# A change to a kernel

A Trainium2 kernel in raw Bass. Each change is traced through the code before it is run; then its result is given, and at the end why.

## The inputs

From the reference program:

~~~python
D_MODEL = 1024
BATCH = 1
SEQ = 512
DEPTH = 1
DEC_BATCH = 1
DEC_SEQ = 32
PAST_LEN = 512
CHUNK = 64
Q_BLOCK = 128
EPS = 1e-6
NEG = -1e30
H_A = 8
DK_A = 64
DV_A = 2 * DK_A
H_B = 8
DK_B = 64
DV_B = 64
N_BUCKETS = 32
MAX_DIST = 128
N_BRANCH = 2
N_KEYS = 128
N_EXPERTS = N_KEYS * N_KEYS
PEER_HEADS = 8
PEER_TOPK = 16
D_QUERY = 256
PEER_BLOCK = 256
QA_W = H_A * 2 * DK_A
KA_W = H_A * 2 * DK_A
VA_W = H_A * DV_A
QB_W = H_B * DK_B
KB_W = H_B * DK_B
VB_W = H_B * DV_B
F_W = H_B
G_W = N_BRANCH * D_MODEL
PROJ_WIDTH = QA_W + KA_W + VA_W + QB_W + KB_W + VB_W + F_W + G_W
kernel_name = "diff_fox_peer_streaming_encoder_step"
_drawn_inputs = setup_inputs
def setup_inputs(seed: int = 0) -> dict:
    key = jax.random.key(seed)
    ks = jax.random.split(key, 26)
    f32 = jnp.float32
    def nrm(k, shape, scale):
        return jax.random.normal(k, shape, f32) * scale
    return {
        "x_prompt": nrm(ks[0], (BATCH, SEQ, D_MODEL), 1.0),
        "x_sample": nrm(ks[1], (DEC_BATCH, DEC_SEQ, D_MODEL), 1.0),
        "cache_a_k": nrm(ks[2], (DEPTH, DEC_BATCH, PAST_LEN, H_A, 2, DK_A), 1.0),
        "cache_a_v": nrm(ks[3], (DEPTH, DEC_BATCH, PAST_LEN, H_A, DV_A), 1.0),
        "cache_b_k": nrm(ks[4], (DEPTH, DEC_BATCH, PAST_LEN, H_B, DK_B), 1.0),
        "cache_b_v": nrm(ks[5], (DEPTH, DEC_BATCH, PAST_LEN, H_B, DV_B), 1.0),
        "cache_b_logf": jax.nn.log_sigmoid(3.0 + nrm(ks[6], (DEPTH, DEC_BATCH, PAST_LEN, H_B), 0.5)),
        "rel_bias": nrm(ks[7], (N_BUCKETS, H_A), 0.5),
        "w_in": nrm(ks[8], (DEPTH, D_MODEL, PROJ_WIDTH), D_MODEL ** -0.5),
        "b_f": 3.0 + nrm(ks[9], (DEPTH, H_B), 0.5),
        "lam_q1": nrm(ks[10], (DEPTH, DK_A), 0.1),
        "lam_k1": nrm(ks[11], (DEPTH, DK_A), 0.1),
        "lam_q2": nrm(ks[12], (DEPTH, DK_A), 0.1),
        "lam_k2": nrm(ks[13], (DEPTH, DK_A), 0.1),
        "subln_g": 1.0 + nrm(ks[14], (DEPTH, DV_A), 0.05),
        "w_pa": nrm(ks[15], (DEPTH, VA_W, D_MODEL), VA_W ** -0.5),
        "w_pb": nrm(ks[16], (DEPTH, VB_W, D_MODEL), VB_W ** -0.5),
        "w_o": nrm(ks[17], (DEPTH, D_MODEL, D_MODEL), D_MODEL ** -0.5),
        "norm1_g": 1.0 + nrm(ks[18], (DEPTH, D_MODEL), 0.05),
        "norm2_g": 1.0 + nrm(ks[19], (DEPTH, D_MODEL), 0.05),
        "peer_wq": nrm(ks[20], (DEPTH, D_MODEL, PEER_HEADS * D_QUERY), D_MODEL ** -0.5),
        "peer_subkeys": nrm(ks[21], (DEPTH, PEER_HEADS, 2, N_KEYS, D_QUERY // 2), (D_QUERY // 2) ** -0.5),
        "peer_u": nrm(ks[22], (DEPTH, N_EXPERTS, D_MODEL), D_MODEL ** -0.5),
        "peer_v": nrm(ks[23], (DEPTH, N_EXPERTS, D_MODEL), PEER_HEADS ** -0.5),
        "final_g": 1.0 + nrm(ks[24], (D_MODEL,), 0.05),
    }
def setup_inputs(seed=0):
    import zlib
    import numpy as np
    out = dict(_drawn_inputs(seed))
    spreads = {}
    factors = {'cache_b_logf': 4.621, 'lam_q1': 6.36}
    for name, (base, spread) in spreads.items():
        noise = np.random.default_rng([zlib.crc32(name.encode()), seed]).standard_normal(out[name].shape)
        drawn = base * np.exp(spread * noise) if base else spread * noise
        out[name] = __import__('jax').numpy.asarray(drawn.astype(out[name].dtype))
    for name, factor in factors.items():
        out[name] = (out[name] * factor).astype(out[name].dtype)
    return out
~~~

## The kernel

This version passes the check below. Parts that the changes do not touch are left out, as marked.

~~~python
import math
from contextlib import ExitStack
import concourse.bass as bass
import numpy as np
from concourse import mybir
F32 = mybir.dt.float32
I32 = mybir.dt.int32
U32 = mybir.dt.uint32
ALU = mybir.AluOpType
ACT = mybir.ActivationFunctionType
AX = mybir.AxisListType
P = 128
D = 1024
KT = D // P
SEQ = 512
DEC = 32
PAST = 512
NTOK = SEQ + DEC
TILES = 5
HEADS = 8
# ... lines 21 to 29 left out
TOPK = 16
WIDE_ROWS = 4
PAIRS = WIDE_ROWS * TOPK + (TOPK - WIDE_ROWS) * WIDE_ROWS
SLOTS = HEADS * TOPK
# ... lines 34 to 36 left out
WBUFS = 3
RING = 8
BLOCK = 4
HALF = BLOCK // 2
DIAGS = 9
STAGES = 3
# ... lines 43 to 48 left out
TOPS = [(t, half) for t in range(TILES) for half in range(2 if t in SPLIT or t == JOINT else 1)]
# ... lines 50 to 68 left out
EARLY = 3
Q_ASKED = KEY_ITEMS[EARLY + 2]
ZSTAGES = 4
FINISHED = 4
OPENING = 2
CLOSED = 1
def rows_of(t):
    return P if t < TILES - 1 else DEC
def keys_of(t):
    return P * (t + 1)
def cols_of(t):
    return WIDE if t == JOINT else P
STEPS = [[v] for v in range(8)] + [[v, v + 1] for v in range(8, 16, 2)]
ATTEND, NORM_O, TURN_O = 1, 1 + len(STEPS) + 2, 2 + len(STEPS) + 2
YPROJ = TURN_O + 1
OPROJ = YPROJ + 4
NORM_X = OPROJ + 4
TURN_X = NORM_X + 1
QPROJ = TURN_X + 1
SCORE = QPROJ + 8
TOP = SCORE + 1
PIECES = TOP + 11
PACKS = 4
S_NORM, S_TURN = 1 + PACKS + 1, 2 + PACKS + 1
LATE_AT = {0: [2 + 3 * i // 2 for i in range(11)], 1: [2 + i for i in range(11)], 2: [14 + i for i in range(11)]}
def turn_of(t, half=0):
    return TOPS.index((t, half))
def score_tasks(v):
    return (2 * v, 2 * v + 1) if v < 8 else (v + 8,)
def weight_items(event):
    what, i, p = event
    if what == "project":
        return [("z", p - 1) if p else ("f", 0)]
    if what != "front":
        return []
    if YPROJ <= p < OPROJ:
        return [("pa", p - YPROJ), ("pb", p - YPROJ)]
    if OPROJ <= p < NORM_X:
        return [("o", p - OPROJ)]
    if QPROJ <= p < SCORE:
        return [("q", p - QPROJ)]
    return [("sk", 0)] if p == SCORE else []
def weight_of(event):
    what, i, p = event
    if what == "project":
        return 11.5 if i == 1 else 4.6
    if i == 2 and (YPROJ <= p < NORM_X or QPROJ <= p < SCORE):
        return 4.5 if p < OPROJ else 3.0 if p < NORM_X else 2.7
# ... lines 117 to 123 stand in the diff
        return 4.4
    if p == 0:
        return 4.0
    if ATTEND <= p < NORM_O:
        return 5.0
    if p >= TOP:
        return 4.0 if i in SPLIT else 6.0
    if OPROJ <= p < NORM_X or QPROJ <= p < SCORE:
        return 1.8
    return 4.0 if p in (NORM_O, TURN_O, NORM_X, TURN_X) else 3.5
def wait_of(p):
    if ATTEND <= p < NORM_O or p >= TOP:
        return 5.0 if p < TOP else 4.0
    return 3.0 if p in (NORM_O, TURN_O, NORM_X, TURN_X) else 1.0
def spread(todo, cost, turns):
    total, done, n, out = sum(map(cost, todo)), 0.0, 0, []
    for b in range(turns):
        part = []
        while n < len(todo) and (b == turns - 1 or done < total * (b + 1) / turns):
            part.append(todo[n])
            done += cost(todo[n])
            n += 1
        out.append(part)
    return out
def make_plan():
    plan = [("norm_h", 0, 0), ("turn_h", 0, 0), ("lambdas", 0, 0)]
    for i in range(HEADS):
        plan += [("project", 0, GROUP_ITEMS[i]), ("toeplitz", i, 0)]
    behind = {0: [("bias", 0, 0)], 1: [("norm_h", 1, 0), ("load_x", 2, 0)], 6: [("turn_h", 1, 0), ("mask", 0, 0)]}
    for n, i in enumerate(GROUP_ITEMS[HEADS:]):
        plan += [("project", 0, i)] + behind.get(n, [])
    gates, queries, keys = ([("project", g, i) for i in items]
                            for g, items in ((2, GATE_ITEMS), (4, QUERY_ITEMS), (1, KEY_ITEMS[:EARLY])))
    beside_front = {NORM_O: queries[:1], NORM_X: queries[1:2],
                    TURN_O: [("norm_h", 2, 0), ("load_x", 3, 0)],
                    YPROJ: [("turn_h", 2, 0), ("norm_h", 3, 0), ("load_x", 4, 0)],
                    YPROJ + 1: [("turn_h", 3, 0), ("norm_h", 4, 0)],
                    YPROJ + 2: [("turn_h", 4, 0), ("keep_h", 1, 0)]}
    for n, part in enumerate(spread(gates, lambda e: 1.0, NORM_O)):
        beside_front[n + 1] = part + beside_front.get(n + 1, [])
    for n, part in enumerate(spread(queries[2:] + keys, lambda e: 11.8 if e[1] == 1 and e[2] else 5.0, PIECES - SCORE)):
        beside_front[SCORE + n] = part
    for p in range(PIECES):
        plan += [("front", 0, p)] + beside_front.get(p, [])
    for t in range(JOINT):
        ahead = [("project", 1, i) for i in KEY_ITEMS[EARLY:]] if t == 0 else []
        if t == 1:
            ahead = [("project", KEPT_Q, i) for i in QUERY_ITEMS] + [("project", KEPT, i) for i in GATE_ITEMS]
        ahead += [("front", t + 1, p) for p in range(YPROJ)]
        if t + 1 == JOINT:
            ahead += [("sample", TILES - 1, p) for p in range(S_TURN + 1)]
        ahead += [("front", t + 1, p) for p in range(YPROJ, PIECES)]
        late = OPENING if t else 0
        parts = [[]] * late + spread(ahead, weight_of, SLOTS // HALF - FINISHED - late)
        if t == 0:
            plan.append(parts[0].pop(0))
        for b in range(SLOTS // HALF):
# ... lines 181 to 188 left out
    for b in range(SLOTS // HALF):
        plan.append(("experts", JOINT, b))
        if b == CLOSED:
            plan.append(("finish", JOINT - 1, 0))
        if 2 <= b < 2 + 2 * 11 and b % 2 == 0:
            plan.append(("late_top", JOINT, b // 2 - 1))
        if 26 <= b < 26 + 3 * 11 and b % 3 == 2:
            plan.append(("sample_top", TILES - 1, (b - 26) // 3))
        if b == 6:
            plan.append(("pack", TILES - 1, 0))
    for b in range(SLOTS // 4 // HALF):
        plan.append(("experts", TILES - 1, b))
        if b == CLOSED:
            plan.append(("finish", JOINT, 0))
    return plan + [("finish", TILES - 1, 0)]
def cols_of_group(g):
    return sum(rows_of(t) for t in (GROUPS[g] if g < len(GROUPS) else GATE_GROUPS[g] if g in GATE_GROUPS else QUERY_GROUPS[g]))
def units_of(g, i):
    kind = PROJ[i][0]
    if kind == "f":
        return [(0,)]
    if kind in ("va", "vb"):
        return [GROUPS[g][j:j + 2] for j in range(0, len(GROUPS[g]), 2)]
    return [(0, 1)] if g in (0, 4) else [(0,), (1,)]
PLAN = make_plan()
UNITS, SAVES, SAVED_BY = {}, {}, []
_n = 0
for _what, _g, _i in PLAN:
    if _what == "project":
        UNITS[_g, _i], SAVES[_g, _i] = _n, len(SAVED_BY)
        _n += len(units_of(_g, _i))
        SAVED_BY += [_g] * len(units_of(_g, _i)) if PROJ[_i][0] in ("qa", "qb", "g") else []
        UNITS[_g, CHUNKS], SAVES[_g, CHUNKS] = _n, len(SAVED_BY)
WEIGHTS = [item for event in PLAN for item in weight_items(event)]
def landed_counts():
    count, out = [0] * WBUFS, []
    for n, _ in enumerate(WEIGHTS):
        count[n % WBUFS] += 16
        out.append(count[n % WBUFS])
    return out
LANDED = landed_counts()
def beside():
    out, stage, at = {}, "attend", None
    last = max(n for n, event in enumerate(PLAN) if event[0] == "front")
    for n, (what, i, p) in enumerate(PLAN):
        if what == "experts":
            at = (i, p)
            out[at] = "opening" if i and p < OPENING else stage if n < last else "nothing"
# ... lines 237 to 243 stand in the diff
                stage = "turn"
            out[at] = stage
# ... lines 246 to 257 stand in the diff
ADDERS = adder_counts()
def maker_counts():
    counts, out, stage = {"scalar": 0, "vector": 0}, [], beside()
    for s, (adder, n) in enumerate(ADDERS):
        who = "scalar" if stage[s // SLOTS, s % SLOTS // HALF] == "route" else "vector"
        counts[who] += adder == "tensor"
        out.append((who, counts[who]))
    return out
MAKERS = maker_counts()
def v_adds(who, s):
    return max([count for name, count in ADDERS[:s] if name == who], default=0)
def bucket_table():
    half, exact = N_BUCKETS // 2, N_BUCKETS // 4
    rel = np.arange(REL) - 255
    n = np.abs(rel)
    nf = np.maximum(n, 1).astype(np.float32)
    large = exact + (np.log(nf / np.float32(exact)) / np.float32(math.log(MAX_DIST / exact))
                     * np.float32(half - exact)).astype(np.int32)
    bucket = np.where(rel > 0, half, 0) + np.where(n < exact, n, np.minimum(large, half - 1))
    hot = (np.arange(N_BUCKETS)[:, None] == bucket[None, :]).astype(np.float32)
    hot[half - 1] -= 1.0
    return hot
def decay_table():
    t = np.zeros((16, 12), np.float32)
    t[0:8, 0], t[8:16, 1] = -1.0, 1.0
    t[8:16, 2], t[0:8, 3] = 1.0, 1.0
    for r in range(16):
        t[r, 4 + 4 * (r % 2) + r % 8 // 2] = 1.0
    return t
class Pairs:
    def __init__(self, M):
        self.flat = M.rearrange("p (h n) -> p h n", n=PAIRS)
        self.wide = self.flat[:, :, 0:WIDE_ROWS * TOPK].rearrange("p h (a b) -> p h a b", b=TOPK)
        self.narrow = self.flat[:, :, WIDE_ROWS * TOPK:PAIRS].rearrange("p h (a b) -> p h a b", b=WIDE_ROWS)
class FrontArea:
    def __init__(self, M):
        self.oa = M[:, 0:1024]
        self.ob = M[:, 1024:1536]
        self.oaT = M[:, 1536:2560].rearrange("p (k q) -> p k q", k=8)
        self.obT = M[:, 2560:3072].rearrange("p (k q) -> p k q", k=4)
        self.prob = M[:, 1536:3712].rearrange("p (b n) -> p b n", b=4)
        self.aT = M[:, 3712:4736].rearrange("p (b n) -> p b n", b=2)
        self.gates = M[:, 3072:5120]
        self.sq = M[:, 3072:4096]
        self.mT = M[:, 0:1024].rearrange("p (k q) -> p k q", k=8)
        self.ybg = M[:, 1024:1152]
        self.xbT = M[:, 1536:2560].rearrange("p (k q) -> p k q", k=8)
        self.pqT = M[:, 3072:5120].rearrange("p (k q) -> p k q", k=16)
# ... lines 306 to 387 left out
def build(nc, d):
    with ExitStack() as ctx:
# ... lines 390 to 395 left out
        ring_all = sb("ring", [P, RING * 2 * D])
        ring = ring_all[:, :].rearrange("p (r n) -> p r n", r=RING)
# ... lines 398 to 400 left out
        va = sb("va", [P, TILES, HEADS * DVA])
        vb = sb("vb", [P, TILES, HEADS * DVB])
# ... lines 403 to 407 left out
        ident = sb("ident", [P, P])
# ... lines 409 to 419 left out
        vsum = sb("vsum", [P, D])
# ... lines 421 to 423 left out
        idx = sb("idx", [P, 2, SLOTS], I32)
        stage = sb("stage", [P, STAGES, BLOCK], I32)
        gw = sb("gw", [P, 2, SLOTS])
        dots = sb("dots", [P, RING])
        gel = sb("gel", [P, RING])
        gelw = sb("gelw", [P, RING])
        diag = sb("diag", [P, DIAGS, P])
# ... lines 431 to 435 left out
        sstat = sb("sstat", [P, 16])
# ... lines 437 to 444 left out
        ones_g, cscan_g = (vsum[0:16, i * most:(i + 1) * most] for i in range(2))
# ... lines 446 to 460 left out
        xs = va[xs_rows, TILES - 1, :]
        xbs = qT[xs_rows, 0:D]
        tops = {(JOINT, half): JointTop(F, half) for half in range(2)}
        tops[TILES - 1, 0] = SampleTop(F, qT[:, D:D + 4 * P])
# ... lines 465 to 476 left out
        acc = psum("acc", 1024)
        w_landed = [sem(f"w_landed{i}") for i in range(WBUFS)]
        w_used = sem("w_used")
        x_landed = [sem(f"x_landed{t}") for t in range(TILES)]
# ... lines 481 to 490 left out
        ssq_sum = sem("ssq_sum")
# ... lines 492 to 549 left out
        row_landed = [sem(f"row_landed{r}") for r in range(RING)]
        seeded = sem("seeded")
        dotted = sem("dotted")
        gelued = sem("gelued")
        coef_set = sem("coef_set")
        gel_weighed = sem("gel_weighed")
        diag_scaled = sem("diag_scaled")
        v_added = sem("v_added")
        v_added_dve = sem("v_added_dve")
        coefd_set = sem("coefd_set")
        adders = {"tensor": v_added, "vector": v_added_dve}
        acc_read = sem("acc_read")
        y_ready = sem("y_ready")
        summed = sem("summed")
# ... lines 564 to 567 left out
        zt_all = [nc.dram_tensor(f"zt{t}", (P, 28, rows_of(t)), F32, kind="Internal").ap() for t in (0, TILES - 1)]
        zt_mid = nc.dram_tensor("zt_mid", (TILES - 2, P, 28, P), F32, kind="Internal").ap()
        h_kept = nc.dram_tensor("h_kept", (P, KT, n2), F32, kind="Internal").ap()
        zt_joint = nc.dram_tensor("zt_joint", (P, 16, WIDE), F32, kind="Internal").ap()
        zt = [zt_all[0]] + [zt_mid[t] for t in range(TILES - 2)] + [zt_all[1]]
# ... lines 573 to 615 left out
        def slots_of(t):
            return SLOTS if t < 4 else SLOTS // 4
        @block.sync
        def _(sp):
# ... lines 620 to 639 left out
            def load_cache():
# ... lines 641 to 644 left out
                load_q(sp, TILES - 1)
# ... lines 646 to 648 left out
            ahead_of_kept = PLAN[:PLAN.index(("project", KEPT_Q, QUERY_ITEMS[0]))]
# ... lines 650 to 653 left out
            for n, (kind, piece) in enumerate(WEIGHTS):
# ... lines 655 to 660 left out
                if n == WBUFS:
                    sp.dma_start(va[64:96, TILES - 1, :], d["norm2_g"].broadcast_to([32, D])).then_inc(rows_landed, 16)
                    sp.dma_start(va[96:128, TILES - 1, :], d["final_g"].rearrange("(o n) -> o n", o=1).broadcast_to([32, D])
# ... lines 664 to 675 left out
        def _(pool):
            nc.gpsimd.memset(ident[:, :], 0.0).then_inc(zeroed, 1)
# ... lines 678 to 686 left out
            nc.gpsimd.affine_select(out=ident[:, :], in_=ident[:, :], compare_op=ALU.not_equal, fill=1.0,
# ... lines 688 to 695 left out
            def gather(k, a, slot, waits):
                for who, value in waits:
                    pool.wait_ge(who, value)
                if waits:
                    pool.sem_inc(slot_free, 1)
                pool.indirect_dma_start(
                    out=ring[:, slot, :], out_offset=None, in_=d["uv"],
                    in_offset=bass.IndirectOffsetOnAxis(ap=stage[:, a, k:k + 1], axis=0),
                ).then_inc(row_landed[slot], 16)
            def experts(t, b, h):
                s0 = SLOTS * t + BLOCK * b
                q = s0 // BLOCK
                a = q % STAGES
                if b == SLOTS // BLOCK // 2 and h == 0 and (t, 1) in TOPS:
# ... lines 710 to 714 left out
                if h == 0:
                    if q >= STAGES:
                        pool.wait_ge(dotted, s0 - BLOCK * (STAGES - 1))
                    nc.gpsimd.tensor_copy(stage[:, a, :], idx[:, t % 2, BLOCK * b:BLOCK * b + BLOCK]
                                          ).then_inc(staged[a], 1)
                    pool.wait_ge(staged[a], q // STAGES + 1)
                for k in range(HALF * h, HALF * h + HALF):
                    s = s0 + k
                    waits = []
                    if s >= RING:
                        who, count = ADDERS[s - RING]
                        waits = [(dotted, s - RING + 1), (adders[who], count)]
                    gather(k, a, s % RING, waits)
            for what, t, b in PLAN:
                if what == "experts":
                    experts(t, b // 2, b % 2)
        @block.scalar
        def _(act):
            steps = [0]
            def step(ins):
                steps[0] += 1
                ins.then_inc(act_step, 1)
                act.wait_ge(act_step, steps[0])
# ... lines 738 to 742 left out
            def rms_root_(rows, a, b):
                norms[0] += 1
                act.wait_ge(ssq_mean, norms[0])
                nc.scalar.activation(sstat[rows, a:b], sst[rows, a:b], ACT.Sqrt).then_inc(rms_root, 1)
# ... lines 747 to 784 left out
            def keep_h(_, __):
                act.wait_ge(h_stored, 8 * TILES)
# ... lines 787 to 790 left out
            def project(g, i):
# ... lines 792 to 799 left out
                for m, unit in enumerate(units_of(g, i)):
# ... lines 801 to 818 left out
                    else:
# ... lines 820 to 824 left out
                        else:
                            b, turn = (SAVES[g, i] + m) % ZSTAGES, (SAVES[g, i] + m) // ZSTAGES
                            if turn:
# ... lines 828 to 834 left out
                    if kind in z_first:
# ... lines 836 to 844 left out
                        else:
                            act.dma_start(zt_mid[1:3, :, k0, :].rearrange("t p q -> p t q"),
                                          dst[:, 0, 0:2 * P].rearrange("p (t q) -> p t q", q=P)).then_inc(z_saved[b], 16)
                            act.dma_start(zt[TILES - 1][:, k0, :], dst[:, 0, 2 * P:n]).then_inc(z_saved[b], 16)
# ... lines 849 to 855 left out
            def attend(t, s):
# ... lines 857 to 871 left out
            def sample(p):
                t = TILES - 1
# ... lines 874 to 893 left out
                elif p == S_NORM:
# ... lines 895 to 913 left out
            def front(t, p):
# ... lines 915 to 920 left out
                elif ATTEND <= p < NORM_O:
                    attend(t, p - ATTEND)
                elif p == NORM_O:
# ... lines 924 to 960 left out
                elif p == SCORE:
                    for q in range(4):
                        act.wait_ge(sc_mm, 4 * t + q + 1)
                        part = tops[t, q // 2].sc[0:nq, 4 * (q % 2):4 * (q % 2) + 4, :] if (t, 1) in TOPS else fa(t).sc[0:nq, 4 * q:4 * q + 4, :]
                        nc.scalar.activation(part,
                                             banks(t)[q][0:nq, 0:512].rearrange("p (k q) -> p k q", k=4), ACT.Copy
                                             ).then_inc(sc_stored, 1)
                    if t == JOINT:
                        act.wait_ge(sc_mm, 4 * t + 5)
                        nc.scalar.activation(tops[TILES - 1, 0].sc, pt[:, 0:512].rearrange("p (k q) -> p k q", k=4), ACT.Copy
                                             ).then_inc(sc_stored, 1)
                elif p == PIECES - 1:
                    act.wait_ge(g_shift, turn_of(t) + 1)
                    nc.scalar.activation(tops[t, 0].gex, tops[t, 0].gsh, ACT.Exp).then_inc(g_exp, 1)
            def pack_sample():
                t = TILES - 1
                act.wait_ge(xb_ready, t + 1)
                act.wait_ge(y_saved, 16 * (t - 1))
                for q in range(4):
                    act.dma_start(xb[DEC * q:DEC * q + DEC, t % 2, :], xbs).then_inc(packed, 16)
            def late_top(t, i):
                if i == 10:
                    act.wait_ge(g_shift, turn_of(t, 1) + 1)
                    nc.scalar.activation(tops[t, 1].gex, tops[t, 1].gsh, ACT.Exp).then_inc(g_exp, 1)
            def sample_top(i):
                if i == 10:
                    a = tops[TILES - 1, 0]
                    act.wait_ge(g_shift, turn_of(TILES - 1) + 1)
                    nc.scalar.activation(a.gex, a.gsh, ACT.Exp).then_inc(g_exp, 1)
            def gelu(slot, count):
                act.wait_ge(dotted, count)
                nc.scalar.activation(gel[:, slot:slot + 1], dots[:, slot:slot + 1], ACT.Gelu).then_inc(gelued, 1)
            def make_diag(t, s):
                slot, j, n = s % RING, s % SLOTS, ADDERS[s][1]
                made = MAKERS[s][1]
                act.wait_ge(gelued, s + 1)
                nc.scalar.activation(gelw[:, slot:slot + 1], gel[:, slot:slot + 1], ACT.Copy,
                                     scale=gw[:, t % 2, j:j + 1]).then_inc(gel_weighed, 1)
                if n > DIAGS:
                    act.wait_ge(v_added, n - DIAGS)
                act.wait_ge(gel_weighed, made)
                nc.scalar.activation(diag[:, (n - 1) % DIAGS, :], ident[:, :], ACT.Copy,
                                     scale=gelw[:, slot:slot + 1]).then_inc(diag_scaled, 1)
            def experts(t, b, h):
                s0 = SLOTS * t + BLOCK * b + HALF * h
                for s in range(s0, s0 + HALF):
                    gelu(s % RING, s + 1)
                for s in range(s0, s0 + HALF):
                    if ADDERS[s][0] == "tensor" and MAKERS[s][0] == "scalar":
# ... lines 1010 to 1015 stand in the diff
                rms_root_(slice(0, nq), 8, 9)
                act.wait_ge(y_ready, t + 1)
                out = d["o_y"][P * t:P * t + nq, :]
                act.dma_start(out, xb[0:nq, t % 2, :]).then_inc(y_saved, 16)
            load_x(0, 0)
            load_x(1, 0)
            act_stages = {"toeplitz": toeplitz, "bias": load_bias, "lambdas": lambdas, "load_x": load_x, "norm_h": norm_h, "turn_h": turn_h, "project": project, "front": front, "keep_h": keep_h, "load_h": load_h, "late_top": late_top}
            for what, t, p in PLAN:
                if what == "experts":
                    experts(t, p // 2, p % 2)
                elif what in act_stages:
                    act_stages[what](t, p)
                elif what == "sample":
                    sample(p)
                elif what == "sample_top":
                    sample_top(p)
                elif what == "pack":
                    pack_sample()
                elif what == "finish":
                    finish(t)
            act.wait_ge(kv_saved, 16 * 6)
            act.wait_ge(logf_saved, 16 * len(GROUPS))
            act.wait_ge(y_saved, 16 * TILES)
        @block.tensor
        def _(pe):
            item = [0]
            def next_w():
                n = item[0]
                pe.wait_ge(w_landed[n % WBUFS], LANDED[n])
                item[0] += 1
                return wbuf[:, n % WBUFS]
            pe.wait_ge(consts, 9)
            def spread_row(nq, row):
                for c, bank in enumerate((pt, po)):
                    last = nc.tensor.matmul(bank[0:nq, 0:512], spread_g[64:128, row, 0:nq],
                                            va[64:128, TILES - 1, c * 512:(c + 1) * 512], start=True, stop=True)
                return last
            def toeplitz(h, _):
                if h == 0:
                    pe.wait_ge(rb_spread, 1)
                    pe.wait_ge(h_stored, 8)
                if h >= 2:
                    pe.wait_ge(toep_copied, h - 1)
                nc.tensor.matmul((pt if h % 2 == 0 else po)[:, 0:REL], rbb[:, h, :], hot, start=True, stop=True
                                 ).then_inc(toep_mm, 1)
            def turn_h(t, _):
                r = rows_of(t)
# ... lines 1063 to 1068 left out
                for half, bank in enumerate((pt, po)):
                    for k in range(4):
                        f = 4 * half + k
                        last = nc.tensor.transpose(bank[:, k * r:(k + 1) * r], xin[0:r, t % 2, f * P:(f + 1) * P],
                                                   ident[0:r, 0:r])
                    last.then_inc(h_turned, 1)
            def project(g, i):
# ... lines 1076 to 1113 left out
                pe.sem_inc(w_used, 1)
            def attend(t, step_):
# ... lines 1116 to 1144 left out
                def add_bias(n):
                    s = score_bank(t, n)
                    h = n // 2
                    if n < 16:
                        if t == 0:
                            last = nc.tensor.matmul(s[0:nq, 0:P], ident[0:nq, 0:nq], bias[0:nq, h, P:2 * P],
                                                    start=False, stop=True)
                        else:
                            last = nc.tensor.matmul(s[0:nq, nk - 2 * P:nk], ident[0:nq, 0:nq], bias[0:nq, h, :],
                                                    start=False, stop=True)
                    else:
                        last = nc.tensor.matmul(s[0:nq, nk - nq:nk], ident[:, 0:nq], causal[:, 0:nq],
# ... lines 1157 to 1159 left out
                def turn(u):
# ... lines 1161 to 1168 left out
                    for j in tiles:
                        last = nc.tensor.transpose(pt[:, j * nq:(j + 1) * nq], p[0:nq, j * P:(j + 1) * P],
                                                   ident[0:nq, 0:nq])
# ... lines 1172 to 1192 left out
                if before:
                    turn(before[0])
                if todo:
                    biases(todo)
                if len(before) > 1:
                    turn(before[1])
                for i in range(len(before)):
                    pv(before[i], i == 1)
            def sample(p):
                t = TILES - 1
                q = q_of(t)
                eye = ident[0:DEC, 0:DEC]
# ... lines 1205 to 1223 left out
                def biases(step_):
                    at = [(i, slice(DEC * i, DEC * i + DEC)) for i in range(4)]
                    if step_ < 2:
                        for m in range(2):
                            s = sample_bank(m)
                            for i, rows in at:
                                h = 4 * step_ + i
                                nc.tensor.matmul(s[rows, PAST - P:PAST], eye, bias[0:DEC, h, 0:P], start=False, stop=True)
                            for i, rows in at:
# ... lines 1233 to 1238 left out
                    for i, rows in at:
                        for m, s, r in halves:
                            nc.tensor.matmul(s[rows, 0:PAST], foxq[r, i, 0:DEC], ckey[r, 0:PAST], start=False, stop=True)
                    for i, rows in at:
# ... lines 1243 to 1245 left out
                    for m, s, r in halves:
                        for i, rows in at:
                            b = slice(32 * m, 32 * m + DEC)
                            last = nc.tensor.matmul(s[rows, PAST:NTOK], ident[b, b], causal[b, b], start=False, stop=True)
                        last.then_inc(scored, 1)
                def turn(u):
# ... lines 1252 to 1261 left out
                    for j in range(4):
                        nc.tensor.transpose(pt[:, j * P:(j + 1) * P], src[:, j * P:(j + 1) * P], ident[:, :])
                    nc.tensor.transpose(sample_tail(u)[0:DEC, 3 * P:4 * P], src[:, PAST:NTOK], ident[:, :]).then_inc(turned, 1)
# ... lines 1265 to 1282 left out
                elif p in (2, 3):
                    scores(p - 1)
                    turn(p - 2)
                    biases(p - 1)
                    pv(p - 2)
                elif p in (4, 5):
                    turn(p - 2)
                    pv(p - 2)
                elif p == S_TURN:
                    pe.wait_ge(oa_normed, t + 1)
                    for j, src in enumerate((joint.oaS[:, 0:P], joint.oaS[:, P:2 * P], joint.obS[:, :])):
                        last = nc.tensor.transpose(pt[:, j * P:(j + 1) * P], src, ident[:, :])
                    last.then_inc(o_turned, 1)
            def turn_o(t, j):
                nq = rows_of(t)
                dst = po if j == 1 else pt
                for k in range(4):
                    src = fa(t).ob[0:nq, k * P:(k + 1) * P] if j == 0 else fa(t).oa[0:nq, (4 * j - 4 + k) * P:(4 * j - 3 + k) * P]
                    last = nc.tensor.transpose(dst[:, k * nq:(k + 1) * nq], src, ident[0:nq, 0:nq])
                last.then_inc(o_turned, 1)
            def front(t, p):
                nq = rows_of(t)
                if ATTEND <= p < NORM_O:
                    attend(t, p - ATTEND)
                elif p == NORM_O:
# ... lines 1308 to 1314 left out
                elif YPROJ <= p < OPROJ:
# ... lines 1316 to 1329 left out
                    pe.sem_inc(w_used, 1)
# ... lines 1331 to 1338 left out
                    pe.sem_inc(w_used, 1)
                elif OPROJ <= p < NORM_X:
# ... lines 1341 to 1353 left out
                    pe.sem_inc(w_used, 1)
                elif p == NORM_X:
                    if t == 0:
                        pe.wait_ge(h_stored, 8 * TILES)
                    pe.wait_ge(rows_landed, 32)
                    spread_row(nq, 0).then_inc(g2_spread, 1)
                elif p == TURN_X:
                    pe.wait_ge(xb_ready, t + (2 if t == JOINT else 1))
                    for half, bank in enumerate((pt, po)):
                        for k in range(4):
                            f = 4 * half + k
                            last = nc.tensor.transpose(bank[:, k * nq:(k + 1) * nq],
                                                       xb[0:nq, t % 2, f * P:(f + 1) * P], ident[0:nq, 0:nq])
                        last.then_inc(xb_turned, 1)
                    if t == JOINT:
                        for f in range(KT):
                            last = nc.tensor.transpose(banks(t)[0][:, f * DEC:(f + 1) * DEC], xbs[:, f * P:(f + 1) * P],
                                                       ident[xs_rows, xs_rows])
                        last.then_inc(xb_turned, 1)
                elif QPROJ <= p < SCORE:
                    if p == QPROJ:
                        pe.wait_ge(xbT_stored, 2 * t + (3 if t == JOINT else 2))
                    c = p - QPROJ
                    w = next_w()
                    for j in range(2):
                        f = 2 * c + j
                        if f >= 4:
                            pe.wait_ge(pq_stored, PC * t + f - 3)
                        for k in range(8):
                            last = nc.tensor.matmul(banks(t)[f % 4][:, 0:cols_of(t)], w[:, k, j * P:(j + 1) * P],
                                                    fa(t).xbT[:, k, 0:cols_of(t)], start=(k == 0), stop=(k == 7))
                        last.then_inc(pq_mm, 1)
                    pe.wait_ge(pq_mm, PC * t + 2 * c + 2)
                    pe.sem_inc(w_used, 1)
                elif p == SCORE:
                    subkT = next_w().rearrange("p a (b k) -> p (a b) k", b=2)
                    pe.wait_ge(pq_stored, PC * t + PC)
                    for q in range(4):
                        for k in range(4):
                            last = nc.tensor.matmul(banks(t)[q][0:nq, k * P:(k + 1) * P], fa(t).pqT[:, 4 * q + k, 0:nq],
                                                    subkT[:, 4 * q + k, :], start=True, stop=True)
                        last.then_inc(sc_mm, 1)
                    if t == JOINT:
                        for q in range(4):
                            for k in range(4):
                                last = nc.tensor.matmul(pt[DEC * q:DEC * q + DEC, k * P:(k + 1) * P],
                                                        fa(t).pqT[:, 4 * q + k, P:WIDE], subkT[:, 4 * q + k, :],
                                                        start=True, stop=True)
                        last.then_inc(sc_mm, 1)
                    pe.wait_ge(sc_mm, 4 * t + (5 if t == JOINT else 4))
                    pe.sem_inc(w_used, 1)
            def seed(t):
                nq = rows_of(t)
                if t:
                    pe.wait_ge(acc_read, t)
                else:
                    pe.wait_ge(sc_stored, 4)
                rows, row = (xs_rows, xs) if t > JOINT else (slice(0, P), x2[:, :])
                for c in range(2):
                    last = nc.tensor.matmul(acc[0:nq, c * 512:(c + 1) * 512], ident[rows, rows],
# ... lines 1414 to 1448 stand in the diff
            for what, t, p in PLAN:
                if what in ("experts", "finish") and held and not (what == "finish" and t < TILES - 1):
                    experts(*held)
                    held = None
                if what == "experts":
                    if t == 0 and p == 0:
                        seed(0)
                    held = (t, p // 2, p % 2)
                elif what == "finish" and t < TILES - 1:
                    seed(t + 1)
                elif what == "sample":
                    if p == S_TURN and held:
                        experts(*held)
                        held = None
                    sample(p)
                elif what in pe_stages:
                    if what == "front" and p in (NORM_O, TURN_O, TURN_X) and held:
                        experts(*held)
                        held = None
                    pe_stages[what](t, p)
        @block.vector
        def _(dve):
            steps = [0]
            def step(ins):
                steps[0] += 1
                ins.then_inc(dve_step, 1)
                dve.wait_ge(dve_step, steps[0])
            norms = [0]
            sums = [0]
            def rms_mean(rows, a, b, width, from_act=True):
                if from_act:
                    sums[0] += 1
                    dve.wait_ge(ssq_sum, sums[0])
                nc.vector.tensor_scalar(sst[rows, a:b], sst[rows, a:b], 1.0 / width, EPS, ALU.mult, ALU.add
                                        ).then_inc(ssq_mean, 1)
            def rms_invert(rows, a, b):
                norms[0] += 1
                dve.wait_ge(rms_root, norms[0])
                r, t = sstat[rows, a:b], newton[rows, 0:b - a]
                step(nc.vector.reciprocal(r, r))
                step(nc.vector.tensor_tensor(t, r, r, ALU.mult))
                step(nc.vector.tensor_tensor(t, t, sst[rows, a:b], ALU.mult))
                step(nc.vector.tensor_scalar(t, t, -0.5, 1.5, ALU.mult, ALU.add))
                step(nc.vector.tensor_tensor(r, r, t, ALU.mult))
            neglam = lams[:, 5:6]
            def lambdas(_, __):
                dve.wait_ge(hot_landed, 32)
                nc.vector.tensor_copy(rbb, rb.rearrange("p (h o) -> p h o", o=1).broadcast_to([N_BUCKETS, HEADS, P])
# ... lines 1497 to 1518 left out
            def turn_h(t, _):
                r = rows_of(t)
                rms_invert(slice(0, r), t, t + 1)
                nc.vector.tensor_scalar(xin[0:r, t % 2, :], xin[0:r, t % 2, :], sstat[0:r, t:t + 1], None, ALU.mult
                                        ).then_inc(x_normed, 1)
            def project(g, i):
# ... lines 1525 to 1541 left out
            def open_attention(t):
                nq = rows_of(t)
                if t == TILES - 1:
# ... lines 1545 to 1557 left out
            def attend(t, s, waiting):
# ... lines 1559 to 1589 left out
            def sample(p):
                t = TILES - 1
# ... lines 1592 to 1621 left out
                elif p == S_NORM:
# ... lines 1623 to 1626 left out
                elif p == S_TURN:
                    rms_invert(slice(0, P), 0, 2)
                    oa_h = joint.oaS.rearrange("p (h e) -> p h e", h=2)
                    nc.vector.tensor_tensor(oa_h, oa_h, sstat[:, 0:2].rearrange("p (h o) -> p h o", o=1)
# ... lines 1631 to 1654 left out
            def max8(vals, src, count, half):
                for j in range(count):
                    last = nc.vector.max(vals(j)[:, 8 * half:8 * half + 8], src(j))
                step(last)
            def index8(vals, index, src, count, half):
                for j in range(count):
# ... lines 1661 to 1663 left out
            def strike8(vals, src, count):
                for j in range(count):
                    last = nc.vector.match_replace(src(j), vals(j)[:, 0:8], src(j), -3.0e38)
                step(last)
            def top(t, i, half=0):
                par = t % 2
                a, turn = tops[t, half], turn_of(t, half)
# ... lines 1671 to 1727 left out
                else:
# ... lines 1729 to 1732 left out
                    dve.wait_ge(g_exp, turn + 1)
                    gexp, part = a.gex, slice(sums_at, sums_at + heads)
                    step(nc.vector.tensor_reduce(sst[:, part], gexp, AX.X, ALU.add))
                    step(nc.vector.reciprocal(sstat[:, part], sst[:, part]))
                    nc.vector.tensor_tensor(gw[:, par, here].rearrange("p (h s) -> p h s", h=heads), gexp,
                                            sstat[:, part].rearrange("p (h o) -> p h o", o=1)
                                            .broadcast_to([P, heads, TOPK]), ALU.mult).then_inc(route_ready, 1)
            def front(t, p, waiting=None):
                nq = rows_of(t)
                if ATTEND <= p < NORM_O:
                    attend(t, p - ATTEND, waiting)
                elif p == NORM_O:
# ... lines 1745 to 1749 left out
                elif p == TURN_O:
                    rms_invert(slice(0, nq), 0, 8)
                    oa_h = fa(t).oa[0:nq, :].rearrange("p (h e) -> p h e", h=HEADS)
                    nc.vector.tensor_tensor(oa_h, oa_h, sstat[0:nq, 0:8].rearrange("p (h o) -> p h o", o=1)
# ... lines 1754 to 1764 left out
                elif p == TURN_X:
# ... lines 1766 to 1770 left out
                    for c, bank in enumerate((pt, po)):
                        cc = slice(c * 512, (c + 1) * 512)
                        last = nc.vector.scalar_tensor_tensor(xb[0:nq, t % 2, cc], x2[0:nq, cc], sstat[0:nq, 0:1],
                                                              bank[0:nq, 0:512], ALU.mult, ALU.mult)
                    last.then_inc(xb_ready, 1)
                    if t == JOINT:
                        for c, bank in enumerate((pt, po)):
                            cc = slice(c * 512, (c + 1) * 512)
                            last = nc.vector.scalar_tensor_tensor(xbs[:, cc], xs[:, cc], sstat[xs_rows, 1:2],
# ... lines 1780 to 1783 left out
            def dot(t, slot, landed):
                dve.wait_ge(row_landed[slot], landed)
                u = ring[:, slot, 0:D]
                nc.vector.tensor_tensor_reduce(out=u, in0=u, in1=xb[:, t % 2, :], scale=1.0, scalar=0.0,
                                               op0=ALU.mult, op1=ALU.add, accum_out=dots[:, slot:slot + 1]
                                               ).then_inc(dotted, 1)
            def weigh(t, slot, parity, g, gelus, adds):
                nq = rows_of(t)
                if adds is not None:
                    dve.wait_ge(v_added, adds)
                dve.wait_ge(gelued, gelus)
                pick = ident if t < TILES - 1 else sel32
                nc.vector.tensor_scalar(diag[:, parity, 0:nq], pick[:, 0:nq], gel[:, slot:slot + 1], g,
                                        ALU.mult, ALU.mult).then_inc(coef_set, 1)
            def add_v(t, slot, turn, g, gelus, coefs, adds):
                dve.wait_ge(gelued, gelus)
                c = coefd[:, turn:turn + 1]
                nc.vector.tensor_scalar(c, gel[:, slot:slot + 1], g, None, ALU.mult).then_inc(coefd_set, 1)
                dve.wait_ge(coefd_set, coefs)
                v = ring[:, slot, D:2 * D]
                if adds is None:
                    if t:
                        dve.wait_ge(summed, t)
                    last = nc.vector.tensor_scalar(vsum[:, :], v, c, None, ALU.mult)
                else:
                    dve.wait_ge(v_added_dve, adds)
                    last = nc.vector.scalar_tensor_tensor(vsum[:, :], v, c, vsum[:, :], ALU.mult, ALU.add)
                last.then_inc(v_added_dve, 1)
            def dots_of(t, b, h):
                for k in range(HALF * h, HALF * h + HALF):
                    s = SLOTS * t + BLOCK * b + k
                    dot(t, s % RING, 16 * (s // RING + 1))
            def weights(t, b, h):
                for k in range(HALF * h, HALF * h + HALF):
                    s = SLOTS * t + BLOCK * b + k
                    who, n = ADDERS[s]
                    weight = gw[:, t % 2, BLOCK * b + k:BLOCK * b + k + 1]
                    if who == "tensor" and MAKERS[s][0] == "vector":
                        weigh(t, s % RING, (n - 1) % DIAGS, weight, s + 1, n - DIAGS if n > DIAGS else None)
                    elif who == "vector":
                        add_v(t, s % RING, n % STAGES, weight, s + 1, n, None if n == v_adds("vector", SLOTS * t) + 1 else n - 1)
            def experts(t, b, h):
                if b == SLOTS // BLOCK // 2 and h == 0 and (t, 1) in TOPS:
                    dve.wait_ge(route_ready, turn_of(t, 1) + 1)
                if b == 0 and h == 0:
                    dve.wait_ge(route_ready, turn_of(t) + 1)
                    if t == TILES - 1:
                        dve.wait_ge(packed, 16 * 4)
                dots_of(t, b, h)
            def finish(t):
# ... lines 1834 to 1836 left out
                dve.wait_ge(summed, t + 1)
                nc.vector.tensor_scalar(xb[0:nq, t % 2, :], acc[0:nq, :], sstat[0:nq, 8:9], None, ALU.mult
# ... lines 1839 to 1845 left out
            dve_stages = {"lambdas": lambdas, "mask": mask_bias, "norm_h": norm_h, "turn_h": turn_h, "project": project}
            waiting = None
            for n, (what, t, p) in enumerate(PLAN):
                if what == "experts":
# ... lines 1850 to 1852 left out
                    if coming[0] != "front" or not ATTEND <= coming[2] < NORM_O:
                        weights(*waiting)
                        waiting = None
                elif what == "front":
                    front(t, p, waiting)
                    waiting = None
                elif what == "sample":
                    sample(p)
                elif what == "late_top":
                    top(t, p, 1)
                elif what == "sample_top":
                    top(t, p)
                elif what in dve_stages:
                    dve_stages[what](t, p)
                elif what == "finish":
# ... lines 1868 to 1911 left out
~~~

## The check

Each version is built for the chip and then run in the instruction-level simulator with its race detector on. The run must end, and the outputs must be finite and agree with the reference within bounds. A version can fail by a data race, a semaphore race, a deadlock, NaN or inf, wrong values, a read of memory that it has not written, or a refusal by the build. The simulator fills memory that was never written with NaN and refuses most reads of bytes that still belong to an earlier tile. The race detector takes semaphore waits and drains, with what follows from them, as order. Queue order serves between TensorE's matmuls and transposes, except in the row-tile case below; on another engine it does not order a compute instruction's write after an earlier compute instruction's read, whatever the distance. It also counts as data races, when nothing orders them, two engines on one PSUM bank and 32-partition quadrant, reads included; two matmuls from different row tiles of one tiling mode into one bank and quadrant; and two Pool instructions in which different Q7 cores both read or both write the same 16 partitions, the cores being counted from each operand's start partition. A wait on an engine's compute instruction covers its earlier compute instructions. Most reads of SBUF or PSUM bytes last written under another tensor's name are refused, padding included.

## Change 1, to the kernel above

~~~diff
--- before.py
+++ after.py
@@ -117,7 +117,7 @@
     if i == 2 and ATTEND <= p < NORM_O:
         return 4.4
     if i == JOINT or what == "sample":
-        return 1.0
+        return 1.3 if what == "front" and ATTEND <= p < NORM_O else 1.0
     if i == 1 and (YPROJ <= p < NORM_X or QPROJ <= p < SCORE):
         return 5.0 if p < OPROJ else 3.5 if p < NORM_X else 3.0
     if i == 1 and ATTEND <= p < NORM_O:
@@ -237,7 +237,7 @@
         elif at and what == "project":
             out[at] = stage = "project"
         elif at and what == "sample":
-            out[at] = stage = "turn" if p >= S_NORM else "sample"
+            out[at] = stage = "turn" if p >= S_NORM else "attend"
         elif at and what == "front":
             stage = "attend" if p < NORM_O else "route" if p >= TOP else "project"
             if p in (NORM_O, TURN_O, NORM_X, TURN_X):
@@ -246,12 +246,13 @@
             if p == PIECES - 1:
                 stage = "nothing"
     return out
-ON_VECTOR = {"sample": (0, 1, 3, 4, 6), "project": (0, 1, 2, 3, 4, 5, 6, 7), "attend": (1, 3, 6), "route": (), "turn": (), "nothing": (1, 4, 6),
+ON_VECTOR = {"project": (0, 1, 2, 3, 4, 5, 6, 7), "attend": (1, 3, 6), "route": (), "turn": (), "nothing": (1, 4, 6),
              "opening": (0, 1, 2, 3, 4, 5, 6, 7)}
+ROWS = SLOTS * (TILES - 1) + SLOTS // 4
 def adder_counts():
     counts, out, stage = {"tensor": 0, "vector": 0}, [], beside()
-    for s in range(SLOTS * (TILES - 1) + SLOTS // 4):
-        who = "vector" if s % 8 in ON_VECTOR[stage[s // SLOTS, s % SLOTS // HALF]] else "tensor"
+    for s in range(ROWS):
+        who = "vector" if s % 8 in ON_VECTOR[stage[s // SLOTS, s % SLOTS // HALF]] and s < ROWS - HALF else "tensor"
         counts[who] += 1
         out.append((who, counts[who]))
     return out
@@ -1010,6 +1011,8 @@
                         make_diag(t, s)
             def finish(t):
                 nq = rows_of(t)
+                if t == TILES - 1:
+                    step(nc.scalar.activation(sstat[0:nq, 15:16], ident[0:nq, 0:1], ACT.Sqrt))
                 act.wait_ge(summed, t + 1)
                 act.wait_ge(dotted, SLOTS * t + slots_of(t))
                 rms_sum(xb[0:nq, t % 2, :], acc[0:nq, :], slice(0, nq), 8)
@@ -1414,35 +1417,42 @@
                                             row[:, c * 512:(c + 1) * 512], start=True, stop=False,
                                             skip_group_check=True)
                 last.then_inc(seeded, 1)
-            def add_v(t, slot, parity, maker, count):
+            def add_v(t, slot, parity, maker, count, ends=False):
                 nq = rows_of(t)
                 pe.wait_ge(diag_scaled if maker == "scalar" else coef_set, count)
                 for c in range(2):
                     last = nc.tensor.matmul(acc[0:nq, c * 512:(c + 1) * 512], diag[:, parity, 0:nq],
                                             ring[:, slot, D + c * 512:D + (c + 1) * 512],
-                                            start=False, stop=False, skip_group_check=True)
+                                            start=False, stop=ends, skip_group_check=True)
                 last.then_inc(v_added, 1)
+                if ends:
+                    pe.wait_ge(v_added, count)
+                    pe.sem_inc(summed, 1)
             def close(t):
                 nq = rows_of(t)
                 pick = ident if t < TILES - 1 else sel32
                 pe.wait_ge(v_added_dve, v_adds("vector", SLOTS * t + slots_of(t)))
                 for c in range(2):
                     last = nc.tensor.matmul(acc[0:nq, c * 512:(c + 1) * 512], pick[:, 0:nq],
-                                            vsum[:, c * 512:(c + 1) * 512], start=False, stop=True,
+                                            vsum[:, c * 512:(c + 1) * 512], start=False, stop=t < TILES - 1,
                                             skip_group_check=True)
-                last.then_inc(summed, 1)
+                if t < TILES - 1:
+                    last.then_inc(summed, 1)
                 coming = min(t + 1, JOINT)
                 pe.wait_ge(xbT_stored, 2 * coming + 2)
                 if coming == JOINT:
                     pe.wait_ge(sc_stored, 4 * JOINT + 5)
                 spread_row(nq, 1).then_inc(gf_spread, 1)
             def experts(t, b, h):
+                ends = b == slots_of(t) // BLOCK - 1 and h
+                if ends and t == TILES - 1:
+                    close(t)
                 for k in range(HALF * h, HALF * h + HALF):
                     s = SLOTS * t + BLOCK * b + k
                     who, n = ADDERS[s]
                     if who == "tensor":
-                        add_v(t, s % RING, (n - 1) % DIAGS, *MAKERS[s])
-                if b == slots_of(t) // BLOCK - 1 and h:
+                        add_v(t, s % RING, (n - 1) % DIAGS, *MAKERS[s], ends=s == ROWS - 1)
+                if ends and t < TILES - 1:
                     close(t)
             pe_stages = {"toeplitz": toeplitz, "turn_h": turn_h, "project": project, "front": front}
             held = None
~~~

### Trace

1. The hunks, in order.
 - `weight_of`: the weight for tile 3's attend pieces goes from 1.0 to 1.3. This alters the plan's spacing.
 - `beside`: sample pieces before S_NORM give stage "attend" instead of "sample".
 - `ON_VECTOR` loses its "sample" key. `ROWS` is new, and the last HALF rows are forced to "tensor".
 - Scalar `finish`: for the last tile, a Sqrt of `ident[0:nq, 0:1]` goes into `sstat[0:nq, 15:16]` through `step`.
 - Tensor `add_v`: `ends` sets `stop`, then does `pe.wait_ge(v_added, count)` and `pe.sem_inc(summed, 1)`.
 - Tensor `close`: for the last tile, no stop and no `then_inc(summed, 1)`.
 - Tensor `experts`: for the last tile, `close` comes before the last half's adds, and `ends` is true for s == ROWS-1.

2. Constants. HEADS = 8 and TOPK = 16 give SLOTS = 128. With TILES = 5, ROWS = 512 + 32 = 544. `slots_of(4)` is 32, so the last half is b = 7, h = 1, holding rows 542 and 543. STEPS has 12 entries, so NORM_O = 15, TURN_O = 16, YPROJ = 17, OPROJ = 21, NORM_X = 25, TURN_X = 26, QPROJ = 27, SCORE = 35, TOP = 36 and PIECES = 47.

3. Plan and stage. Could the missing "sample" key be looked up? `beside` starts with "attend", and its other values are "opening", "project", "turn", "route" and "nothing". The only line that produced "sample" now produces "attend", so every lookup finds a key. All engines walk the same PLAN, ADDERS and MAKERS, so the reweighting moves them together.

4. Last rows. Row 542 has 542 % 8 = 6, which is in "nothing"'s (1, 4, 6). It was a vector row; `s < ROWS - HALF` (542 < 542 is false) makes it a tensor row. Row 543 has residue 7 and is a tensor row anyway. The last half comes after the last front event, so its stage is "nothing" and `MAKERS` names "vector" for both rows. DVE therefore runs `weigh` for them and increments `coef_set`.

5. Early `close(4)`. Can it wait for something that comes after it? It waits for `v_adds("vector", 544)`, the count over all vector rows. None of these is later than row 541, and DVE adds them in `weights` calls before the last one. None of those adds needs row 542 or 543 on the tensor queue. `weigh` waits for `v_added` up to n - 9, which earlier adds on the queue supply. No cycle appears here. `vsum` is complete at that count, so the sum loses no vector row.

6. Accumulation. `close(4)` adds `vsum` into `acc` with start=False, and rows 542 and 543 then add with start=False. Addition order does not matter to the sum, and `skip_group_check=True` remains. The final matmul of each of the two banks carries `stop=ends`, true for row 543. The Trainium skill's PSUM page says last_mm has no observable effect on hardware, so the flag itself changes no value.

7. New Sqrt on the scalar queue. `ident` was built long before and is read throughout. Column 15 of `sstat`: `top` on DVE uses `sstat[:, part]`, whose `sums_at` is on an unprinted line. Even with overlap, DVE's use precedes `route_ready`, which DVE waits for before the last tile's dots. The scalar queue waits for `dotted` up to 544 in `gelu` before reaching `finish(4)`. That orders the write after DVE's use. An fp32 [32,1] activation from SBUF to SBUF is legal, and `step` waits for it.

8. New completion signal. Formerly `last.then_inc(summed, 1)` sat on the last matmul. Now the lines are `last.then_inc(v_added, 1)`, then `pe.wait_ge(v_added, count)`, then `pe.sem_inc(summed, 1)`. Is `count` the `v_added` total? The call is `add_v(t, s % RING, (n - 1) % DIAGS, *MAKERS[s], ends=...)`, so `count` is the second member of `MAKERS[543]`: how many diagonals its maker made. It serves the first wait, `pe.wait_ge(diag_scaled if maker == "scalar" else coef_set, count)`. The `v_added` total is n from ADDERS, which counts every tensor row whoever made its diagonal.

9. Are the two numbers equal? Only if no tensor row has maker "scalar". `maker_counts` names "scalar" in stage "route", which `front` pieces with p >= TOP set. `ON_VECTOR["route"]` is empty, so all rows there are tensor rows. For t = 0, 1, 2 the plan puts `("front", t + 1, p)` for p up to 46 beside tile t's halves, over about 58 to 60 turns. Route pieces weigh 4.0 to 6.0 in most tiles and 1.0 in tile 3. In tile 0 the total is a few hundred at most, so a turn is worth a few units and the route pieces occupy several halves. The loop body that appends the parts is unprinted, but the parts are split across those halves, and each route half has two scalar-made rows. Tiles 0 and 1 alone give roughly ten such halves each, so n - count is tens, well above 9. Step 4's vector maker for row 543 confirms `count` is the smaller tally.

10. Effect at the end. Let n be the last row's tensor count. DVE's `weigh` for row 543 waits for `v_added` >= n - 9 before it increments `coef_set` to `count`. With n - count above 9, `v_added` is already past `count` when the tensor queue may start row 543. The new wait passes at once. Even with a smaller gap, any positive difference means it does not require row 543's completion.

11. Does queue order save `sem_inc`? The PSUM page states that a semaphore increment by a sequencer-only instruction waits only for prior instructions to be dispatched, not completed. The kernel follows that elsewhere, with `pe.wait_ge(pq_mm, PC * t + 2 * c + 2)` before `pe.sem_inc(w_used, 1)`. Here the guarding wait carries the wrong count, so `summed` can reach 5 while row 543's matmuls still write `acc`.

12. Readers. The scalar queue in `finish(4)` does `act.wait_ge(summed, t + 1)`, then waits for `dotted` at 544, then `rms_sum(..., acc[0:nq, ...])`. `dotted` 544 precedes the gelu and the diagonal, so it says nothing of the matmul. The scalar read of both `acc` banks, partitions 0 to 31, is unordered with the tensor write in the same quadrant. DVE's later read of `acc` hangs on the same `summed`.

13. Weighing. The plan, early close and Sqrt hold. The certain fault is the `summed` increment guarded by a maker's count used as a `v_added` count. It leaves the last matmuls unordered with the scalar read of `acc`. Wrong values could follow, but the detector would report the unordered PSUM access first. No semaphore race is expected. The forecast is a data race on `acc`.

Verdict before the run: it fails with a data race (chance of passing: 5 in 100).

### Result

The version failed with a data race.

~~~text
PsumBankConflict: PSUM bank conflict (core 0): Activation READ(acc) and the earlier PE WRITE(acc) both use PSUM bank 6, partitions 0-31, and nothing orders them: the earlier instruction is PE instruction #3722 and engine Activation is only synchronized with PE instructions through #3707.
Prior Instruction I-11928 :  PE Matmult wait:S[coef_set]>=203 out=[dt.float32@acc_set:[[1024, 32], [1, 512]]] in=[dt.float32@ring_set+15360:[[16384, 128], [1, 512]], dt.float32@diag_set:[[1152, 128], [1, 32]]] start_tensor_calc=False stop_tensor_calc=True tile_size=(128, 32) tile_position=(0, 0) 
Current Instruction I-6891 : ACT Activation wait:S[dotted]>=544 out=[dt.float32@xb_set:[[2048, 32], [1, 1024]], dt.float32@sst_set+8:[[16, 32], [1, 1]]] in=[dt.float32@acc_set:[[1024, 32], [1, 1024]], 0, 1, 0] func=ActivationFunctionType.Square  update:S[ssq_sum]++1
~~~

## Trying a fix

Step 8 found it. The earlier instruction is row 543's matmul, whose `coef_set` wait at 203 shows `count` to be the vector maker's tally. The same number in `pe.wait_ge(v_added, count)` lets `summed` rise early, so Activation's `acc` read is ordered through PE #3707 and not #3722.

~~~diff
--- before.py
+++ after.py
@@ -1427,5 +1427,5 @@
                 last.then_inc(v_added, 1)
                 if ends:
-                    pe.wait_ge(v_added, count)
+                    pe.wait_ge(v_added, ADDERS[ROWS - 1][1])
                     pe.sem_inc(summed, 1)
             def close(t):
~~~

`ADDERS[ROWS - 1][1]` is the number of tensor rows, each of which raises `v_added` once, so the wait ends only with row 543's matmuls complete. The early `close(4)` and row 542 precede them in the queue and are covered too. The count is reached exactly, so no deadlock should follow. What remains is a second fault hidden behind the first, such as a clash on `sstat` column 15; the printed waits speak against it. Chance of passing: 90 in 100.

The patched version passed the check.

The pass confirms that a wait for `ADDERS[ROWS - 1][1]` orders the last matmuls before the read of `acc`; the patched version was not run on a chip. The patch cures the fault and keeps every hunk of the change. It adds no further order: `summed` needs that completion anyway. `experts` holds the same number as `n` and could have passed it to `add_v`. The early `close(4)` and the Sqrt passed only along with the rest.

## Why change 1 failed

The rule: a wait covers a matmul only if its value cannot be reached without an increment attached to that matmul or to a later one on the same queue, or without a drain behind it. In the starting kernel, `last.then_inc(summed, 1)` on the closing matmul protected the read.

A chip could be harmed too (not run): the Trainium skill's PSUM page says that a TensorE write against a ScalarE read of one bank and quadrant raises `PSUM_COLLISION`, mostly with wrong data read.

The trace in hindsight. Step 8 decided it, by telling the tally in `MAKERS[543]` from the `v_added` total. Steps 11 and 12 carried it to the unordered read that the message names.

Step 9's "n - count is tens" is an estimate over unprinted plan lines, and the message gives no n. Step 10's point that any positive difference suffices makes the exact gap unneeded. Step 7 left `sums_at` open, on an unprinted line.

The pass of the patched version settles, for the check, the early `close`, the rows forced to tensor and the Sqrt into column 15.

To carry over. When a completion signal moves from a matmul's own increment to a wait followed by a separate increment, check that the waited value is that semaphore's own running total at that matmul, not the count of another semaphore passed in as an argument.
